# A change to a kernel

A Trainium2 kernel in Tile for eight cores. Each change is traced through the code before it is run; then its result is given, and at the end why.

## The inputs

From the reference program:

~~~python
D_MODEL = 1024
BATCH = 1
SEQ = 1024
DEPTH = 1
CHUNK = 64
Q_BLOCK = 128
EPS = 1e-6
MLSTM_HEADS = 4
MLSTM_HD = D_MODEL // MLSTM_HEADS
MLSTM_W = MLSTM_HEADS * MLSTM_HD
CONV_K = 4
DIFF_HEADS = 8
DIFF_HD = D_MODEL // (2 * DIFF_HEADS)
DIFF_W = DIFF_HEADS * 2 * DIFF_HD
RET_HEADS = 4
RET_HD = D_MODEL // RET_HEADS
RET_W = RET_HEADS * RET_HD
FFN_HIDDEN = -(-8 * D_MODEL // (3 * 256)) * 256
IN_SIZES = (MLSTM_W, MLSTM_W, MLSTM_W, MLSTM_W, MLSTM_HEADS, MLSTM_HEADS,
            DIFF_W, DIFF_W, DIFF_W,
            RET_W, RET_W, RET_W, RET_W,
            3 * D_MODEL)
N_IN = sum(IN_SIZES)
kernel_name = "hybrid_mlstm_diffattn_retention_block"
_drawn_inputs = setup_float32
def setup_float32(seed: int = 0) -> dict:
    key = jax.random.key(0)
    ks = jax.random.split(key, 16)
    f32 = jnp.float32
    def nrm(kk, shape, scale):
        return jax.random.normal(kk, shape, f32) * scale
    x = nrm(ks[0], (BATCH, SEQ, D_MODEL), 1.0)
    norm_gains = 1.0 + nrm(ks[1], (DEPTH, 4, D_MODEL), 0.05)
    w_in = nrm(ks[2], (DEPTH, D_MODEL, N_IN), D_MODEL ** -0.5)
    mlstm_conv = nrm(ks[3], (DEPTH, CONV_K, 2 * MLSTM_W), CONV_K ** -0.5)
    f_bias = jnp.broadcast_to(jnp.linspace(3.0, 6.0, MLSTM_HEADS, dtype=f32), (DEPTH, MLSTM_HEADS))
    i_bias = jnp.zeros((DEPTH, MLSTM_HEADS), f32)
    mlstm_gate_bias = jnp.stack([i_bias, f_bias], axis=1) + nrm(ks[4], (DEPTH, 2, MLSTM_HEADS), 0.1)
    diff_lambda = nrm(ks[5], (DEPTH, 4, DIFF_HD), 0.1)
    diff_subln = 1.0 + nrm(ks[6], (DEPTH, 2 * DIFF_HD), 0.05)
    w_mlstm_out = nrm(ks[7], (DEPTH, MLSTM_W, D_MODEL), MLSTM_W ** -0.5)
    w_diff_out = nrm(ks[8], (DEPTH, DIFF_W, D_MODEL), DIFF_W ** -0.5)
    w_ret_out = nrm(ks[9], (DEPTH, RET_W, D_MODEL), RET_W ** -0.5)
    w_out = nrm(ks[10], (DEPTH, D_MODEL, D_MODEL), D_MODEL ** -0.5)
    w_ffn_in = nrm(ks[11], (DEPTH, D_MODEL, 2 * FFN_HIDDEN), D_MODEL ** -0.5)
    w_ffn_out = nrm(ks[12], (DEPTH, FFN_HIDDEN, D_MODEL), FFN_HIDDEN ** -0.5)
    return {"x": x, "norm_gains": norm_gains, "w_in": w_in, "mlstm_conv": mlstm_conv,
            "mlstm_gate_bias": mlstm_gate_bias, "diff_lambda": diff_lambda,
            "diff_subln": diff_subln, "w_mlstm_out": w_mlstm_out, "w_diff_out": w_diff_out,
            "w_ret_out": w_ret_out, "w_out": w_out, "w_ffn_in": w_ffn_in,
            "w_ffn_out": w_ffn_out}
def setup_float32(seed=0):
    import zlib
    import numpy as np
    out = dict(_drawn_inputs(seed))
    spreads = {}
    factors = {}
    for name, (base, spread) in spreads.items():
        noise = np.random.default_rng([zlib.crc32(name.encode()), seed]).standard_normal(out[name].shape)
        drawn = base * np.exp(spread * noise) if base else spread * noise
        out[name] = __import__('jax').numpy.asarray(drawn.astype(out[name].dtype))
    for name, factor in factors.items():
        out[name] = (out[name] * factor).astype(out[name].dtype)
    return out
def setup_inputs():
    return {k: jnp.asarray(v).astype(jnp.bfloat16) for k, v in setup_float32(0).items()}
~~~

## The kernel

This version passes the check below.

~~~python
from contextlib import ExitStack
import ml_dtypes
import numpy as np
import concourse.bass as bass
from concourse import mybir
from concourse.kernels.custom_comms.mesh import tile_mesh_alltoall_device
from concourse.libnrt import PhysicalAddress
from concourse.replica_groups import get_dma_mask_from_physical, logical_to_physical_core_id
F32 = mybir.dt.float32
BF16 = mybir.dt.bfloat16
ALU = mybir.AluOpType
ACT = mybir.ActivationFunctionType
AX = mybir.AxisListType
D = 1024
S = 1024
P = 128
KB = D // P
NT = S // P
HID = 2816
EPS = 1e-6
GROUPS = [list(range(8))]
LAM_INIT = 0.2
NSC = 16
RT = 2.0 ** -6 / (256.0 * EPS) ** 0.5
def input_shard_spec():
    return {}
def _tables():
    sc = np.zeros((8, P, NSC), np.float32)
    for c in range(8):
        m = c < 4
        sc[c, :, 0] = 1.0 if m else 0.0
        sc[c, :, 1] = 0.0 if m else 1.0
        sc[c, :, 2] = 0.0 if m else 20.0
        sc[c, :, 3] = 0.0 if m else 8.0 * RT
        sc[c, :, 4] = 8.0 * RT if m else 0.0
        gam = 1.0 - 2.0 ** (-5.0 - (c - 4))
        sc[c, :, 5] = 0.0 if m else np.log(gam / (1.0 - gam))
        sc[c, :, 6] = 0.5 if m else 0.0
        sc[c, :, 7] = 0.0 if m else 0.5
        sc[c, :, 8] = -np.log(16.0)
        sc[c, :, 9] = 2.0 ** -6 if m else 0.0
        sc[c, :, 10] = np.log(2.0 ** -12)
    pos = np.arange(S)
    ka = np.zeros((8, 64, S), np.float32)
    qa = np.zeros((8, 64, S), np.float32)
    bd = np.zeros((8, 2, P, P), np.float32)
    q = np.arange(P)[:, None]
    k = np.arange(P)[None, :]
    for c in range(8):
        s = 2.0 ** -(c + 1)
        ka[c, 0] = s * (pos // P) * P
        ka[c, 1] = s * (pos % P)
        ka[c, 2] = 1.0
        ka[c, 3] = 1.0
        ka[c, 32] = 1.0
        qa[c, 0] = 1.0
        qa[c, 1] = 1.0
        qa[c, 2] = -s * (pos // P) * P
        qa[c, 3] = -s * (pos % P)
        cor = np.where(k > q, -2.0 * s * (k - q), 0.0)
        cor = np.where((k // 64) <= (q // 64), cor, -1e30)
        bd[c, 0] = cor
        bd[c, 1] = cor.T
    bf = ml_dtypes.bfloat16
    return sc, ka.astype(bf), qa.astype(bf), bd.astype(bf), np.eye(P).astype(bf)
def kernel(tc, ins, outs):
    nc = tc.nc
    with ExitStack() as es:
        _emit(tc, nc, ins, outs[0], es)
def _emit(tc, nc, ins, out, es):
    sc_np, ka_np, qa_np, bd_np, id_np = _tables()
    sc_d = nc.inline_tensor(sc_np)
    ka_d = nc.inline_tensor(ka_np)
    qa_d = nc.inline_tensor(qa_np)
    bd_d = nc.inline_tensor(bd_np)
    id_d = nc.inline_tensor(id_np)
    x = ins["x"][0]
    gains = ins["norm_gains"][0]
    w_in = ins["w_in"][0]
    conv = ins["mlstm_conv"][0]
    gbias = ins["mlstm_gate_bias"][0]
    dlam = ins["diff_lambda"][0]
    subln = ins["diff_subln"]
    w_outs = [ins["w_mlstm_out"][0], ins["w_diff_out"][0], ins["w_ret_out"][0]]
    w_out = ins["w_out"][0]
    w_f1 = ins["w_ffn_in"][0]
    w_f2 = ins["w_ffn_out"][0]
    pid = nc.partition_id()
    half = pid // 4
    head = pid % 4
    const = es.enter_context(tc.sbuf_pool(name="const", bufs=1))
    mem = es.enter_context(tc.sbuf_pool(name="mem", bufs=1))
    work = es.enter_context(tc.sbuf_pool(name="work", bufs=2))
    psum = es.enter_context(tc.psum_pool(name="psum", bufs=1))
    def at(kb, shape, dt, name):
        return mem.tile(shape, dt, name=name, offset=int(kb * 1024))
    turn = {"a": 0, "b": 0, "c": 0}
    def bank(kind, first, count, banks):
        n = turn[kind]
        turn[kind] += 1
        return psum.tile([P, 512 * banks], F32, name=f"ps{kind}{n}", offset=2048 * (first + n % count * banks))
    def big():
        return bank("a", 0, 2, 2)
    def single():
        return bank("c", 0, 4, 1)
    def small():
        return bank("b", 4, 4, 1)
    eng = mybir.EngineType
    es.enter_context(tc.manual_schedule(engines={eng.PE, eng.SP}))
    def cols(dst, c0, n):
        nc.sync.dma_start(out=dst, in_=w_in[:, bass.ds(c0, n)].rearrange("(k p) n -> p k n", p=P))
    xts = []
    def load_x(t):
        xt = at(131 + 2 * t, [P, D], BF16, f"x{t}")
        nc.sync.dma_start(out=xt[:], in_=x[t * P:(t + 1) * P, :])
        xts.append(xt)
    for t in range(4):
        load_x(t)
    ident = const.tile([P, P], BF16, name="ident")
    nc.scalar.dma_start(out=ident[:], in_=id_d[:, :])
    gr = const.tile([32, P], BF16, name="gr")
    nc.scalar.dma_start(out=gr[:], in_=gains.rearrange("g (k p) -> (g k) p", p=P))
    wdk = at(88.75, [P, KB, 2, P], BF16, "wdk")
    cols(wdk[:, :, 1, :], pid * 128 + 5128, 128)
    cols(wdk[:, :, 0, :], pid * 128 + 4104, 128)
    for t in range(4, NT):
        load_x(t)
    wqk = at(24, [P, KB, 2, 256], BF16, "wqk")
    lbase = pid * 256 + half * 6152
    cols(wqk[:, :, 1, :], lbase + 1024, 256)
    sc = const.tile([P, NSC], F32, name="sc")
    nc.sync.dma_start(out=sc[:], in_=sc_d[bass.ds(pid, 1), :, :].rearrange("o p n -> p (o n)"))
    cvr = const.tile([8, 256], BF16, name="cvr")
    nc.sync.dma_start(out=cvr[0:4, :], in_=conv[:, bass.ds(head * 256, 256)])
    nc.sync.dma_start(out=cvr[4:8, :], in_=conv[:, bass.ds(head * 256 + 1024, 256)])
    kaug = [at(92.75 + 2 * c, [P, S], BF16, f"kaug{c}") for c in range(2)]
    qaug = [at(96.75 + 2 * c, [P, S], BF16, f"qaug{c}") for c in range(2)]
    for c in range(2):
        lo = 64 if c == 0 else 0
        nc.sync.dma_start(out=kaug[c][lo:lo + 64, :], in_=ka_d[bass.ds(pid, 1), :, :].rearrange("o r s -> (o r) s"))
        nc.sync.dma_start(out=qaug[c][lo:lo + 64, :], in_=qa_d[bass.ds(pid, 1), :, :].rearrange("o r s -> (o r) s"))
    bd = const.tile([P, 2, P], BF16, name="bd")
    nc.sync.dma_start(out=bd[:], in_=bd_d[bass.ds(pid, 1), :, :, :].rearrange("o c p n -> p (o c) n"))
    cols(wqk[:, :, 0, :], lbase, 256)
    wvg = at(80.5, [P, KB, 516], BF16, "wvg")
    for i in range(3):
        cols(wvg[:, :, i * P:(i + 1) * P], pid * 128 + 11272 + 1024 * i, 128)
    cols(wvg[:, :, 384:512], pid * 128 + 6152, 128)
    wg = const.tile([P, KB, 8], BF16, name="wg")
    nc.sync.dma_start(out=wg[:], in_=w_in[:, 4096:4104].rearrange("(k p) n -> p k n", p=P))
    gbt = const.tile([P, 8], BF16, name="gbt")
    nc.sync.dma_start(out=gbt[:], in_=gbias.rearrange("a o -> (a o)").partition_broadcast(P))
    wvo = at(32, [P, KB, 2, 256], BF16, "wvo")
    cols(wvo[:, :, 0, :], lbase + 2048, 256)
    cols(wvo[:, :, 1, :], lbase + 3072, 256)
    lamt = const.tile([P, 4, 64], BF16, name="lamt")
    nc.sync.dma_start(out=lamt[:], in_=dlam.rearrange("a b -> (a b)").partition_broadcast(P))
    sub = const.tile([P, 1], BF16, name="sub")
    nc.sync.dma_start(out=sub[:], in_=subln.rearrange("o e -> e o"))
    slots = [0, 8, 16, 163, 24, 56, 64, 80.5, 32, 40, 48, 72, 155, 131, 139, 147]
    ring = []
    for b in (0, 2, 1):
        ring += [(w_outs[b], n * 512, 512) for n in range(2)]
    ring += [(w_out, n * 512, 512) for n in range(2)]
    for c0 in range(0, HID, 512):
        ring += [(w_f1, c0, min(512, HID - c0)), (w_f1, HID + c0, min(512, HID - c0))]
    nk2 = HID // P
    for k0 in range(0, nk2, 4):
        ring.append((None, k0, min(4, nk2 - k0)))
    wr = []
    def issue(upto):
        while len(wr) < min(upto, len(ring)):
            n = len(wr)
            w, c0, wd = ring[n]
            t = at(slots[n % len(slots)], [P, KB * 512], BF16, f"wr{n}")
            if w is None:
                v = t[:].rearrange("p (k n) -> p k n", n=1024)
                nc.sync.dma_start(out=v[:, 0:wd, :], in_=w_f2[c0 * P:(c0 + wd) * P, :].rearrange("(k p) n -> p k n", p=P))
            else:
                v = t[:].rearrange("p (k n) -> p k n", n=512)
                nc.sync.dma_start(out=v[:, :, 0:wd], in_=w[:, c0:c0 + wd].rearrange("(k p) n -> p k n", p=P))
            wr.append(v)
    used = [0]
    def done(n):
        used[0] += n
        if used[0] > 2:
            issue(len(slots) + used[0])
    issue(4)
    g1b = const.tile([P, D], BF16, name="g1b")
    nc.sync.dma_start(out=g1b[:], in_=gains[1, :].partition_broadcast(P))
    g3b = const.tile([P, D], BF16, name="g3b")
    nc.sync.dma_start(out=g3b[:], in_=gains[3, :].partition_broadcast(P))
    xo = const.tile([P, D], BF16, name="xo")
    nc.sync.dma_start(out=xo[:], in_=x[bass.ds(pid * P, P), :])
    mhalf = const.tile([P, 8], F32, name="mhalf")
    ones = const.tile([P, P], F32, name="ones")
    tri = const.tile([P, P], F32, name="tri")
    idf = const.tile([P, P], F32, name="idf")
    vd = at(100.75, [P, NT, 132], BF16, "vd")
    nm = at(102.875, [P, NT, P], BF16, "nm")
    gT = const.tile([P, 32], F32, name="gT")
    hT = at(40, [P, KB, S], BF16, "hT")
    ss = const.tile([P, NT], F32, name="ss")
    def rsqrt(dst, src, scale, eps_):
        n = src.shape[-1]
        nc.vector.tensor_scalar(dst, src, scale, eps_, ALU.mult, ALU.add)
        nc.gpsimd.tensor_tensor(dst, dst, mhalf[:, 0:n], ALU.pow)
    CUT = 528
    ssv = const.tile([P, NT], F32, name="ssv")
    diag = at(70, [P, NT, P], BF16, "diag")
    def sq(t):
        jk = at(60 + 2 * (t % 4), [P, D], BF16, f"junk{t}")
        nc.scalar.activation(jk[:, CUT:D], xts[t][:, CUT:D], ACT.Square, scale=D ** -0.5, accum_out=ss[:, t:t + 1])
        nc.vector.tensor_tensor_reduce(
            out=jk[:, 0:CUT], in0=xts[t][:, 0:CUT], in1=xts[t][:, 0:CUT], scale=1.0 / D, scalar=EPS,
            op0=ALU.mult, op1=ALU.add, accum_out=ssv[:, t:t + 1])
    def norm_x(a, e):
        nc.gpsimd.tensor_add(ss[:, a:e], ss[:, a:e], ssv[:, a:e])
        nc.gpsimd.tensor_tensor(ss[:, a:e], ss[:, a:e], mhalf[:, 0:e - a], ALU.pow)
    def diag_x(t, on_act=False):
        if on_act:
            nc.scalar.mul(diag[:, t, :], ident[:], ss[:, t:t + 1])
        else:
            nc.vector.tensor_scalar(diag[:, t, :], ident[:], ss[:, t:t + 1], None, ALU.mult)
    def tr_x(g):
        for k in range(KB):
            ps = small()
            for j in range(4):
                t = g * 4 + j
                nc.tensor.matmul(ps[:, j * P:(j + 1) * P], xts[t][:, k * P:(k + 1) * P], diag[:, t, :], start=True, stop=True)
            dst = hT[:, k, g * 512:(g + 1) * 512]
            if k % 2 == 1:
                nc.scalar.mul(dst, ps[:], gT[:, k:k + 1])
            else:
                nc.vector.tensor_scalar(dst, ps[:], gT[:, k:k + 1], None, ALU.mult)
    def proj_half(ps, w, n):
        for k in range(KB):
            nc.tensor.matmul(ps, w(k), hT[:, k, n * 512:(n + 1) * 512], start=(k == 0), stop=(k == KB - 1))
    def diff_qk(n, which):
        sl_ = slice(n * 512, (n + 1) * 512)
        ps = small()
        proj_half(ps[:], lambda k: wdk[:, k, which, :], n)
        if which == 1:
            nc.scalar.copy(kaug[0][0:64, sl_], ps[0:64, :])
            nc.vector.tensor_copy(kaug[1][64:128, sl_], ps[64:128, :])
        else:
            nc.scalar.mul(qaug[0][0:64, sl_], ps[0:64, :], 0.125)
            nc.vector.tensor_scalar(qaug[1][64:128, sl_], ps[64:128, :], 0.125, None, ALU.mult)
    def warm(n, w, r):
        ps = small()
        for _ in range(n):
            nc.tensor.matmul(ps[:, 0:512], w, r, start=True, stop=True)
    with tc.manual_schedule(engines={eng.Activation, eng.DVE, eng.Pool}):
        nc.gpsimd.memset(mhalf[:], -0.5)
        nc.gpsimd.memset(nm[:], 0.0)
        nc.gpsimd.memset(ones[:], 1.0)
        nc.gpsimd.memset(vd[:, :, 128:132], 1.0)
        nc.gpsimd.affine_select(out=tri[:], in_=ones[:], pattern=[[1, P]], compare_op=ALU.is_ge,
                                fill=0.0, base=0, channel_multiplier=-1)
        nc.gpsimd.tensor_copy(idf[:], ident[:])
        gps = small()
        gpsb = gps[:].bitcast(BF16)
        warm(5, nm[:, 0, :], nm[:, 0:4, :].rearrange("p a b -> p (a b)"))
        nc.tensor.transpose(gpsb[:, 0:32], gr[:], ident[0:32, 0:32])
        warm(7, nm[:, 0, :], nm[:, 0:4, :].rearrange("p a b -> p (a b)"))
        sq(0)
        sq(1)
        sq(2)
        norm_x(0, 3)
        sq(3)
        norm_x(3, 4)
        nc.vector.tensor_copy(gT[:], gpsb[:, 0:32])
        for t in range(4):
            diag_x(t, t == 2)
        tr_x(0)
        sq(4)
        sq(5)
        diff_qk(0, 1)
        sq(6)
        sq(7)
        norm_x(4, 8)
        diff_qk(0, 0)
        for t in range(4, 8):
            diag_x(t)
    gi = const.tile([P, NT, 2], F32, name="gi")
    bias = const.tile([P, 2], F32, name="bias")
    lf = const.tile([P, NT], F32, name="lf")
    lt = const.tile([P, NT], F32, name="lt")
    pre = const.tile([P, NT + 1], F32, name="pre")
    Fc = const.tile([P, NT], F32, name="Fc")
    uc = const.tile([P, NT], F32, name="uc")
    ub = const.tile([P, NT], F32, name="ub")
    mc = const.tile([P, NT], F32, name="mc")
    enm = const.tile([P, NT], F32, name="enm")
    c8 = const.tile([NT, P], F32, name="c8")
    pm = const.tile([P, NT + 1], F32, name="pm")
    tl = const.tile([P, NT], F32, name="tl")
    Mb = at(121, [P, S], F32, "Mb")
    one = ones[:, 0:1]
    nc.gpsimd.tensor_copy(wvg[:, :, 512:513], wg[:, :, bass.ds(head, 1)])
    nc.gpsimd.tensor_copy(wvg[:, :, 513:514], wg[:, :, bass.ds(head + 4, 1)])
    for i in range(2):
        nc.gpsimd.tensor_copy(bias[:, i:i + 1], gbt[:, bass.ds(head + 4 * i, 1)])
    nc.gpsimd.tensor_scalar(bias[:], bias[:], sc[:, 0:1], None, ALU.mult)
    nc.gpsimd.tensor_add(bias[:, 1:2], bias[:, 1:2], sc[:, 5:6])
    nc.gpsimd.memset(pre[:, 0:1], 0.0)
    nc.gpsimd.memset(pm[:, 0:1], 0.0)
    rows = {}
    def row_a():
        nc.vector.tensor_scalar(lf[:], gi[:, :, 1], sc[:, 0:1], bias[:, 1:2], ALU.mult, ALU.add)
        nc.scalar.activation(lt[:], lf[:], ACT.Abs)
        nc.scalar.activation(lt[:], lt[:], ACT.Exp, scale=-1.0)
        nc.scalar.activation(lt[:], lt[:], ACT.Ln, bias=1.0)
        nc.vector.scalar_tensor_tensor(out=lf[:], in0=lf[:], scalar=0.0, in1=lt[:], op0=ALU.min, op1=ALU.subtract)
        nc.vector.tensor_tensor_scan(out=pre[:, 1:NT + 1], data0=one.to_broadcast([P, NT]), data1=lf[:], initial=0.0,
                                     op0=ALU.mult, op1=ALU.add)
        nc.vector.tensor_scalar(uc[:], gi[:, :, 0], sc[:, 0:1], bias[:, 0:1], ALU.mult, ALU.add)
    def row_b():
        ps = small()
        nc.tensor.matmul(ps[:, 0:NT], tri[:], lf[:], start=True, stop=False)
        nc.tensor.matmul(ps[:, 0:NT], ones[:], pre[:, 0:NT], start=False, stop=True)
        nc.vector.tensor_sub(uc[:], uc[:], ps[:, 0:NT])
        nc.vector.tensor_copy(Fc[:], ps[:, 0:NT])
    def row_c():
        ps = small()
        nc.tensor.matmul(ps[0:NT, 0:P], uc[:], idf[:], start=True, stop=True)
        nc.vector.tensor_tensor_scan(out=c8[:], data0=one[0:NT].to_broadcast([NT, P]), data1=ps[0:NT, 0:P], initial=0.0,
                                     op0=ALU.mult, op1=ALU.max)
        nc.vector.tensor_scalar(ub[:], uc[:], -float(np.log(16.0)), None, ALU.add)
    c3 = const.tile([72, P], BF16, name="c3")
    id3 = const.tile([72, NT], BF16, name="id3")
    cr = const.tile([NT, P], F32, name="cr")
    nc.gpsimd.memset(c3[:], 0.0)
    nc.gpsimd.tensor_add(id3[:], ident[0:72, 0:8], ident[0:72, 32:40])
    nc.gpsimd.tensor_add(id3[:], id3[:], ident[0:72, 64:72])
    def row_split():
        nc.vector.tensor_copy(c3[0:8, :], c8[:])
        nc.vector.tensor_sub(cr[:], c8[:], c3[0:8, :])
        nc.vector.tensor_copy(c3[32:40, :], cr[:])
        nc.vector.tensor_copy(c3b[:], cr[:])
        nc.vector.tensor_sub(cr[:], cr[:], c3b[:])
        nc.vector.tensor_copy(c3[64:72, :], cr[:])
    c3b = const.tile([NT, P], BF16, name="c3b")
    def row_d():
        mb = [small(), small()]
        for j in range(NT):
            nc.tensor.matmul(mb[j // 4][:, j % 4 * P:(j % 4 + 1) * P], id3[:, j:j + 1].to_broadcast([72, P]), c3[:], start=True, stop=True)
        ps = small()
        nc.tensor.matmul(ps[:, 0:NT], c8[:], idf[0:NT, 0:NT], start=True, stop=True)
        mv = [m[:].rearrange("p (j n) -> p j n", n=P) for m in mb]
        for n in range(2):
            nc.vector.tensor_copy(tl[:, n * 4:n * 4 + 4], mv[n][:, :, P - 1])
        nc.vector.tensor_tensor_scan(out=pm[:, 1:NT + 1], data0=tl[:], data1=tl[:], initial=0.0, op0=ALU.max, op1=ALU.max)
        for n in range(2):
            nc.vector.tensor_tensor(Mb[:, n * 512:(n + 1) * 512].rearrange("p (j n) -> p j n", n=P), mv[n],
                                    pm[:, n * 4:n * 4 + 4].unsqueeze(2).to_broadcast([P, 4, P]), ALU.max)
        nc.vector.tensor_tensor(mc[:], ps[:, 0:NT], pm[:, 0:NT], ALU.max)
        nc.vector.tensor_add(mc[:], mc[:], Fc[:])
        nc.scalar.activation(enm[:], mc[:], ACT.Exp, scale=-2.0, bias=sc[:, 10:11])
    taps = const.tile([P, 2, 2, 4], F32, name="taps")
    cps = small()
    cpsb = cps[:].bitcast(BF16)
    for h in range(2):
        nc.tensor.transpose(cpsb[:, h * 8:(h + 1) * 8], cvr[:, h * P:(h + 1) * P], ident[0:8, 0:8])
    nc.vector.tensor_scalar(taps[:].rearrange("p a b c -> p (a b c)"), cpsb[:, 0:16], sc[:, 6:7], None, ALU.mult)
    nc.vector.tensor_scalar(taps[:, :, :, 3], taps[:, :, :, 3], sc[:, 7:8], None, ALU.add)
    lp = const.tile([P, 2, 64], F32, name="lp")
    nc.gpsimd.tensor_mul(lp[:], lamt[:, 0:4:2, :], lamt[:, 1:4:2, :])
    ls = const.tile([P, 2], F32, name="ls")
    nc.vector.reduce_sum(ls[:], lp[:], AX.X)
    nc.scalar.activation(ls[:], ls[:], ACT.Exp)
    nlam = const.tile([P, 1], F32, name="nlam")
    nc.vector.tensor_scalar(nlam[:], ls[:, 1:2], ls[:, 0:1], -LAM_INIT, ALU.subtract, ALU.add)
    sub8 = const.tile([P, 1], F32, name="sub8")
    nc.vector.tensor_scalar(sub8[:], sub[:], 1.0 - LAM_INIT, None, ALU.mult)
    lin = {}
    def lin_qk(b, h, ns=(0, 1)):
        if 0 in ns:
            raw = at(72 + 2.25 * h, [P, S + 4], BF16, f"raw{b}{h}")
            nc.gpsimd.memset(raw[:, 0:4], 0.0)
            lin[b, h] = raw, at(56 + 4 * h, [P, S], F32, f"acc{b}{h}")
        raw, acc = lin[b, h]
        for n in ns:
            ps = small()
            proj_half(ps[:], lambda k: wqk[:, k, b, h * P:(h + 1) * P], n)
            nc.scalar.copy(raw[:, 4 + n * 512:516 + n * 512], ps[:])
            nc.scalar.mul(acc[:, n * 512:(n + 1) * 512], ps[:], taps[:, h, b, 3:4])
        if 1 not in ns:
            return
        for j in range(3):
            nc.vector.scalar_tensor_tensor(out=acc[:], in0=raw[:, j + 1:j + 1 + S], scalar=taps[:, h, b, j:j + 1],
                                           in1=acc[:], op0=ALU.mult, op1=ALU.add)
        lin[b, h] = acc
    def lin_act(b, h):
        acc = lin[b, h]
        th = at(64 + 4 * h, [P, S], F32, f"th{b}{h}")
        nc.scalar.activation(th[:], acc[:], ACT.Tanh, scale=sc[:, 0:1], bias=sc[:, 2:3])
        dst = at(104.875 + 4 * b + 2 * h, [P, S], BF16, f"lin{b}{h}")
        nc.vector.scalar_tensor_tensor(out=dst[:], in0=th[:], scalar=1.0, in1=acc[:], op0=ALU.add, op1=ALU.mult)
        lin[b, h] = dst
    tgs = at(156, [P, NT, 384], BF16, "tgs")
    def vd_gates(t):
        pg, pv = small(), small()
        for k in range(KB):
            h = hT[:, k, t * P:(t + 1) * P]
            nc.tensor.matmul(pg[:, 0:384], h, wvg[:, k, 0:384], start=(k == 0), stop=(k == KB - 1))
            nc.tensor.matmul(pv[:, 0:130], h, wvg[:, k, 384:514], start=(k == 0), stop=(k == KB - 1))
        nc.vector.tensor_copy(vd[:, t, 0:P], pv[:, 0:128])
        nc.vector.tensor_copy(gi[:, t, :], pv[:, 128:130])
        nc.scalar.activation(tgs[:, t, :], pg[:, 0:384], ACT.Tanh, scale=0.5)
    vl = at(112.875, [P, NT, 260], BF16, "vl")
    nc.vector.tensor_copy(vl[:, :, 256:257], sc[:, 9:10].to_broadcast([P, NT, 1]))
    og = at(117, [P, NT, 256], BF16, "og")
    vops = {}
    def lin_vo_half(t, g):
        if g == 0:
            vops[t] = small()
        ps = vops[t]
        for k in range(g * 4, g * 4 + 4):
            nc.tensor.matmul(ps[:], hT[:, k, t * P:(t + 1) * P], wvo[:, k, :, :].rearrange("p a b -> p (a b)"),
                             start=(k == 0), stop=(k == KB - 1))
        if g == 0:
            return
        nc.scalar.copy(vl[:, t, 0:256], ps[:, 0:256])
        tz = at(76.5 + t % 2, [P, 256], F32, f"tz{t}")
        nc.scalar.activation(tz[:], ps[:, 256:512], ACT.Tanh, scale=0.5)
        zz = at(78.5 + t % 2, [P, 256], F32, f"zz{t}")
        nc.vector.tensor_scalar(zz[:], ps[:, 256:512], sc[:, 3:4], sc[:, 4:5], ALU.mult, ALU.add)
        nc.vector.scalar_tensor_tensor(out=og[:, t, :], in0=tz[:], scalar=1.0, in1=zz[:], op0=ALU.add, op1=ALU.mult)
    mrow = [96, 32]
    def row_max(i, c):
        ps = big()
        w = (i + 1) * P
        for n in range(0, w, 512):
            e = min(n + 512, w)
            last = e == w
            nc.tensor.matmul(ps[:, n:e], qaug[c][:, i * P:(i + 1) * P], kaug[c][:, n:e], start=True, stop=not last)
            if last:
                nc.tensor.matmul(ps[:, i * P:w], ident[:], bd[:, 0, :], start=False, stop=True)
        nc.vector.tensor_reduce(nm[:, i, mrow[c]:mrow[c] + 1], ps[:, 0:w], AX.X, ALU.max, negate=True)
    def max_rows(g):
        ps = small()
        for j in range(4):
            nc.tensor.matmul(ps[:, j * P:(j + 1) * P], nm[:, g * 4 + j, :], ident[:], start=True, stop=True)
        nc.vector.tensor_copy(qaug[0][96:97, g * 512:(g + 1) * 512], ps[96:97, :])
        nc.scalar.copy(qaug[1][32:33, g * 512:(g + 1) * 512], ps[32:33, :])
    def chunks(j):
        a = j * P
        r = []
        while a < S:
            e = min(S, (a // 512 + 1) * 512)
            r.append((a, e))
            a = e
        return r
    poff = [0.25 * sum(NT - i for i in range(j)) for j in range(NT)]
    pd = [[None] * NT, [None] * NT]
    pl = [None] * NT
    late = [False]
    def score_bank(j):
        if j < 4:
            return big(), 0
        return (single() if late[0] else small()), 512
    def diff_scores(j, c):
        ps, o = score_bank(j)
        for a, e in chunks(j):
            first = a == j * P
            nc.tensor.matmul(ps[:, a - o:e - o], kaug[c][:, j * P:(j + 1) * P], qaug[c][:, a:e], start=True, stop=not first)
            if first:
                nc.tensor.matmul(ps[:, a - o:a - o + P], ident[:], bd[:, 1, :], start=False, stop=True)
        pd[c][j] = at(131 + 9 * c + poff[j], [P, S - j * P], BF16, f"pd{c}_{j}")
        nc.scalar.activation(pd[c][j][:], ps[:, j * P - o:S - o], ACT.Exp)
    def lin_scores(j):
        ps, o = score_bank(j)
        for a, e in chunks(j):
            for h in range(2):
                nc.tensor.matmul(ps[:, a - o:e - o], lin[1, h][:, j * P:(j + 1) * P], lin[0, h][:, a:e], start=(h == 0), stop=(h == 1))
        wt = at(158 + 2 * (j % 2), [P, S], BF16, f"wt{j}")
        dg = work.tile([P, P], F32, name="dg")
        nc.vector.tensor_scalar(dg[:], Mb[:, j * P:(j + 1) * P], uc[:, j:j + 1], 0.0, ALU.subtract, ALU.max)
        nc.scalar.activation(dg[:], dg[:], ACT.Exp, scale=-1.0, bias=sc[:, 8:9])
        nc.gpsimd.affine_select(out=wt[:, j * P:(j + 1) * P], in_=dg[:], pattern=[[1, P]], compare_op=ALU.is_ge,
                                fill=0.0, base=0, channel_multiplier=-1)
        if j < NT - 1:
            nc.scalar.activation(wt[:, (j + 1) * P:S], Mb[:, (j + 1) * P:S], ACT.Exp, scale=-1.0, bias=ub[:, j:j + 1])
        pl[j] = at(149 + poff[j], [P, S - j * P], BF16, f"pl{j}")
        nc.vector.tensor_mul(pl[j][:], ps[:, j * P - o:S - o], wt[:, j * P:S])
    sd = at(125, [P, NT, P], BF16, "sd")
    oa = at(88.75, [P, NT, P], F32, "oa")
    so_d = const.tile([P, NT], F32, name="so_d")
    dparts = {}
    def diff_values(i):
        ps = single()
        for c in range(2):
            for j in range(i + 1):
                nc.tensor.matmul(ps[:, c * 256:c * 256 + 129], pd[c][j][:, (i - j) * P:(i - j + 1) * P], vd[:, j, 0:129],
                                 start=(j == 0), stop=(j == i))
        rr = work.tile([P, 2], F32, name=f"rr{i % 2}")
        nc.vector.reciprocal(rr[:], ps[:, 0:512].rearrange("p (c n) -> p c n", c=2)[:, :, 128])
        o1 = work.tile([P, P], F32, name=f"o1{i % 2}")
        nc.vector.tensor_scalar(rr[:, 1:2], rr[:, 1:2], nlam[:], None, ALU.mult)
        nc.scalar.mul(o1[:], ps[:, 256:384], rr[:, 1:2])
        dparts[i] = (ps, rr, o1)
    def diff_fin(i):
        ps, rr, o1 = dparts[i]
        nc.vector.scalar_tensor_tensor(out=oa[:, i, :], in0=ps[:, 0:128], scalar=rr[:, 0:1], in1=o1[:], op0=ALU.mult, op1=ALU.add)
        jk = work.tile([P, P], BF16, name="jk2")
        nc.scalar.activation(jk[:], oa[:, i, :], ACT.Square, accum_out=so_d[:, i:i + 1])
    hds = [None] * 4
    def diff_norm(g):
        s2 = slice(g * 2, g * 2 + 2)
        rsqrt(so_d[:, s2], so_d[:, s2], 1.0 / P, EPS)
    def diff_scale(g):
        hd = work.tile([P, 2, P], BF16, name=f"hd{g % 2}")
        for d in range(2):
            nc.scalar.mul(hd[:, d, :], oa[:, g * 2 + d, :], so_d[:, g * 2 + d:g * 2 + d + 1])
        hds[g] = hd
    def diff_transpose(g):
        tp = single()
        tpb = tp[:].bitcast(BF16)
        for j in range(2):
            nc.tensor.transpose(tpb[:, j * P:(j + 1) * P], hds[g][:, j, :], ident[:])
        nc.vector.tensor_scalar(sd[:, g * 2:g * 2 + 2, :].rearrange("p a b -> p (a b)"), tpb[:, 0:256], sub8[:], None, ALU.mult)
    sl = at(127, [P, NT, 256], BF16, "sl")
    hms = [None] * NT
    parts = {}
    def lin_values(i):
        ps = small()
        for j in range(i + 1):
            nc.tensor.matmul(ps[:, 0:257], pl[j][:, (i - j) * P:(i - j + 1) * P], vl[:, j, 0:257],
                             start=(j == 0), stop=(j == i))
        dn = work.tile([P, 1], F32, name="dn")
        nc.vector.tensor_scalar(dn[:], ps[:, 256:257], ps[:, 256:257], enm[:, i:i + 1], ALU.mult, ALU.max)
        jk = work.tile([P, 256], BF16, name="jk3")
        so = work.tile([P, 1], F32, name=f"so2{i % 2}")
        nc.scalar.activation(jk[:], ps[:, 0:256], ACT.Square, scale=RT, accum_out=so[:])
        nc.gpsimd.tensor_add(so[:], so[:], dn[:])
        nc.gpsimd.tensor_tensor(so[:], so[:], mhalf[:, 0:1], ALU.pow)
        parts[i] = (ps, so)
    def lin_fin(i):
        ps, so = parts[i]
        hm = const.tile([P, 256], BF16, name=f"hm{i % 4}")
        nc.vector.scalar_tensor_tensor(out=hm[:], in0=ps[:, 0:256], scalar=so[:], in1=og[:, i, :], op0=ALU.mult, op1=ALU.mult)
        hms[i] = hm
    def lin_transpose(i):
        tp = single()
        tpb = tp[:].bitcast(BF16)
        for d in range(2):
            for h in range(2):
                o = (d * 2 + h) * P
                nc.tensor.transpose(tpb[:, o:o + P], hms[i + d][:, h * P:(h + 1) * P], ident[:])
        nc.scalar.copy(sl[:, i:i + 2, :].rearrange("p a b -> p (a b)"), tpb[:, 0:512])
    rd = const.tile([P, 8, P], BF16, name="rd")
    rl = const.tile([P, 8, 256], BF16, name="rl")
    tgr = const.tile([P, 8, 384], BF16, name="tgr")
    gate = const.tile([1, 8], BF16, name="gate")
    if True:
        lin_qk(1, 0, (0,))
        with tc.manual_schedule(engines={eng.Activation, eng.DVE}):
            tr_x(1)
        diff_qk(1, 1)
        diff_qk(1, 0)
        lin_qk(1, 0, (1,))
        vd_gates(0)
        lin_act(1, 0)
        row_max(0, 0)
        vd_gates(1)
        row_max(0, 1)
        lin_qk(1, 1)
        row_max(1, 0)
        vd_gates(2)
        lin_act(1, 1)
        row_max(1, 1)
        vd_gates(3)
        row_max(2, 0)
        row_max(2, 1)
        lin_qk(0, 0)
        row_max(3, 0)
        vd_gates(4)
        lin_act(0, 0)
        row_max(3, 1)
        vd_gates(5)
        row_max(4, 0)
        lin_qk(0, 1)
        issue(5)
        max_rows(0)
        row_max(4, 1)
        vd_gates(6)
        lin_act(0, 1)
        row_max(5, 0)
        vd_gates(7)
        row_a()
        tile_mesh_alltoall_device(tc, tgr[:], tgs[:], replica_groups=GROUPS)
        issue(8)
        row_max(5, 1)
        lin_vo_half(0, 0)
        row_max(6, 0)
        lin_vo_half(0, 1)
        row_max(6, 1)
        lin_vo_half(1, 0)
        row_max(7, 0)
        lin_vo_half(1, 1)
        row_max(7, 1)
        row_b()
        lin_vo_half(2, 0)
        max_rows(1)
        lin_vo_half(2, 1)
        row_c()
        row_split()
        lin_vo_half(3, 0)
        diff_scores(0, 0)
        row_d()
        lin_vo_half(3, 1)
        diff_scores(0, 1)
        for t in range(4, 8):
            if t > 4:
                lin_scores(2 * (t - 5) + 1)
            lin_vo_half(t, 0)
            diff_scores(t - 3, 0)
            diff_scores(t - 3, 1)
            lin_vo_half(t, 1)
            lin_scores(2 * (t - 4))
        lin_scores(7)
        issue(12)
        late[0] = True
        hs = ExitStack()
        heads = hs.enter_context(tc.collective(replica_groups=GROUPS, shared_outs=[rl[:], rd[:]], sems=2))
        A2A = "R P S F -> S P R F"
        hs.enter_context(tc.manual_schedule(engines={eng.Activation, eng.DVE, eng.Pool}))
        lin_values(0)
        diff_scores(5, 0)
        diff_scores(5, 1)
        lin_values(1)
        diff_scores(6, 0)
        diff_scores(6, 1)
        lin_values(2)
        lin_fin(0)
        diff_scores(7, 0)
        diff_scores(7, 1)
        lin_values(3)
        lin_fin(1)
        diff_values(0)
        lin_values(4)
        lin_fin(2)
        lin_transpose(0)
        diff_fin(0)
        lin_values(5)
        lin_fin(3)
        diff_values(1)
        lin_values(6)
        lin_fin(4)
        diff_fin(1)
        lin_transpose(2)
        lin_values(7)
        lin_fin(5)
        diff_values(2)
        lin_transpose(4)
        lin_fin(6)
        diff_fin(2)
        diff_values(3)
        lin_fin(7)
        diff_values(4)
        lin_transpose(6)
        heads.remote_dma_broadcast_einops(rl[:], sl[:], remote_sem=heads.sems[0], rearrange=A2A)
        diff_norm(0)
        diff_fin(3)
        diff_norm(1)
        diff_scale(0)
        diff_fin(4)
        diff_values(5)
        diff_scale(1)
        diff_fin(5)
        diff_norm(2)
        diff_values(6)
        diff_transpose(0)
        diff_fin(6)
        diff_values(7)
        diff_transpose(1)
        diff_scale(2)
        diff_fin(7)
        diff_norm(3)
        heads.wait_inc(heads.sems[0], 16, acquire=[rl[:]])
        nc.sync.dma_start(out=gate[:], in_=rl[0:1, 0, 0:8])
        issue(13)
        diff_scale(3)
        yb = at(92.75, [P, 3, D], BF16, "yb")
        yT = at(98.75, [P, KB, P], BF16, "yT")
        def branch(b, lhs, w0, between=None):
            for n in range(2):
                w = wr[w0 + n]
                ps = small()
                for k in range(KB):
                    if between and (n, k) in between:
                        between[n, k]()
                    nc.tensor.matmul(ps[:], lhs(k), w[:, k, :], start=(k == 0), stop=(k == KB - 1))
                done(1)
                nc.vector.scalar_tensor_tensor(
                    out=yb[:, b, n * 512:(n + 1) * 512].rearrange("p (c n) -> p c n", n=P),
                    in0=tgr[:, n * 4:n * 4 + 4, b * P:(b + 1) * P], scalar=1.0,
                    in1=ps[:].rearrange("p (c n) -> p c n", n=P), op0=ALU.add, op1=ALU.mult)
                if b == 2:
                    c = slice(n * 512, (n + 1) * 512)
                    nc.vector.tensor_add(yb[:, 0, c], yb[:, 0, c], yb[:, 2, c])
        def diff_end():
            diff_transpose(3)
            heads.remote_dma_broadcast_einops(rd[:], sd[:], remote_sem=heads.sems[1], rearrange=A2A)
            heads.wait_inc(heads.sems[1], 16, acquire=[rd[:]])
            nc.sync.dma_start(out=gate[:], in_=rd[0:1, 0, 0:8])
            issue(len(slots) + used[0])
        branch(0, lambda k: rl[:, k // 2, (k % 2) * P:(k % 2 + 1) * P], 0, {(1, 0): lambda: diff_transpose(2)})
        branch(2, lambda k: rl[:, 4 + k // 2, (k % 2) * P:(k % 2 + 1) * P], 2, {(0, 1): diff_end})
        hs.close()
        branch(1, lambda k: rd[:, k, :], 4)
        for n in range(2):
            ps = small()
            for kk in range(4):
                k = n * 4 + kk
                for m, b in enumerate((0, 1)):
                    nc.tensor.matmul(ps[:, kk * P:(kk + 1) * P], yb[:, b, k * P:(k + 1) * P], ident[:], start=(m == 0), stop=(m == 1))
            f = nc.scalar.mul if n == 0 else nc.vector.tensor_scalar_mul
            f(yT[:, n * 4:(n + 1) * 4, :].rearrange("p a b -> p (a b)"), ps[:], 0.5)
        njk = [0]
        def sumsq(dst, src, eng):
            njk[0] += 1
            jk = at(100.75 + njk[0] % 4, [P, 512], BF16, f"jks{njk[0]}")[:, 0:src.shape[-1]]
            if eng == 0:
                nc.scalar.activation(jk, src, ACT.Square, accum_out=dst)
            else:
                nc.vector.tensor_tensor_reduce(out=jk, in0=src, in1=src, scale=1.0, scalar=0.0, op0=ALU.mult, op1=ALU.add, accum_out=dst)
        def rstd(parts, name):
            r = work.tile([P, 1], F32, name=name)
            nc.vector.tensor_scalar(r[:], parts[:, 0:1], 1.0 / D, EPS, ALU.mult, ALU.add)
            for i in range(1, parts.shape[-1]):
                nc.vector.tensor_scalar(r[:], parts[:, i:i + 1], 1.0 / D, r[:], ALU.mult, ALU.add)
            nc.gpsimd.tensor_tensor(r[:], r[:], mhalf[:, 0:1], ALU.pow)
            return r
        x1 = at(104.875, [P, D], F32, "x1o")
        h2T = at(110.875, [P, KB, P], BF16, "h2To")
        yg = at(118.5, [P, D], BF16, "ygo")
        dr = at(120.5, [P, P], BF16, "dr")
        s1 = work.tile([P, 2], F32, name="s1")
        s2 = work.tile([P, 2], F32, name="s2")
        yps = []
        order = es.enter_context(ExitStack())
        order.enter_context(tc.manual_schedule(engines={eng.Activation, eng.DVE, eng.Pool}))
        for n in range(2):
            w = wr[6 + n]
            ps = small()
            yps.append(ps)
            for k in range(KB):
                nc.tensor.matmul(ps[:], yT[:, k, :], w[:, k, :], start=(k == 0), stop=(k == KB - 1))
            done(1)
            sumsq(s1[:, n:n + 1], ps[:], 0)
            if n == 0:
                nc.vector.tensor_mul(yg[:, 0:512], ps[:], g1b[:, 0:512])
        r1 = rstd(s1, "r1")
        nc.vector.tensor_mul(yg[:, 512:1024], yps[1][:], g1b[:, 512:1024])
        nc.vector.tensor_scalar(dr[:], ident[:], r1[:], None, ALU.mult)
        xps = [small(), small()]
        for k in range(KB):
            nc.tensor.matmul(xps[k // 4][:, k % 4 * P:(k % 4 + 1) * P], xo[:, k * P:(k + 1) * P], ident[:], start=(k % 4 == 0), stop=False,
                             skip_group_check=True)
        warm(3, ident[:], g1b[:, 0:512])
        for n in range(2):
            for kk in range(4):
                k = n * 4 + kk
                nc.tensor.matmul(xps[n][:, kk * P:(kk + 1) * P], yg[:, k * P:(k + 1) * P], dr[:], start=False, stop=(kk == 3),
                                 skip_group_check=True)
        nc.vector.tensor_mul(h2T[:, 0:4, :], xps[0][:].rearrange("p (k n) -> p k n", n=P),
                             gT[:, 16:20].unsqueeze(2).to_broadcast([P, 4, P]))
        for kk in range(4):
            nc.scalar.mul(h2T[:, 4 + kk, :], xps[1][:, kk * P:(kk + 1) * P], gT[:, 20 + kk:21 + kk])
        for n in range(2):
            c = slice(n * 512, (n + 1) * 512)
            nc.vector.scalar_tensor_tensor(out=x1[:, c], in0=yg[:, c], scalar=r1[:], in1=xo[:, c], op0=ALU.mult, op1=ALU.add)
            sumsq(s2[:, n:n + 1], x1[:, c], 0)
        r2 = rstd(s2, "r2")
        r2h = work.tile([P, 1], F32, name="r2h")
        nc.vector.tensor_scalar(r2h[:], r2[:], 0.5, None, ALU.mult)
        r2q = work.tile([P, 1], F32, name="r2q")
        nc.vector.tensor_mul(r2q[:], r2h[:], r2[:])
        order.close()
        fT = at(112.875, [P, nk2, P], BF16, "fTo")
        pend = []
        def ffn_transpose(bank=small):
            f, k0, nb = pend.pop(0)
            tp = bank()
            tpb = tp[:].bitcast(BF16)
            for j in range(nb):
                nc.tensor.transpose(tpb[:, j * P:(j + 1) * P], f[:, j * P:(j + 1) * P], ident[:])
            nc.scalar.copy(fT[:, k0:k0 + nb, :].rearrange("p a b -> p (a b)"), tpb[:, 0:nb * P])
        c0 = 0
        while c0 < HID:
            n = min(512, HID - c0)
            ib_ = c0 // 512
            wa, wu = wr[8 + 2 * ib_], wr[9 + 2 * ib_]
            ps = big()
            if c0 == 0:
                warm(3, ident[:], g1b[:, 0:512])
            for k in range(KB):
                nc.tensor.matmul(ps[:, 0:n], h2T[:, k, :], wa[:, k, 0:n], start=(k == 0), stop=(k == KB - 1))
            for k in range(KB):
                if k == 4 and pend and c0 + 512 < HID:
                    ffn_transpose()
                nc.tensor.matmul(ps[:, 512:512 + n], h2T[:, k, :], wu[:, k, 0:n], start=(k == 0), stop=(k == KB - 1))
            done(2)
            th = at(124.5 + 2 * (ib_ % 2), [P, 512], F32, f"fth{ib_}")
            nc.scalar.activation(th[:, 0:n], ps[:, 0:n], ACT.Tanh, scale=r2h[:])
            nc.vector.scalar_tensor_tensor(out=th[:, 0:n], in0=th[:, 0:n], scalar=1.0, in1=ps[:, 0:n], op0=ALU.add, op1=ALU.mult)
            f = at(128.5 + ib_ % 2, [P, 512], BF16, f"ff{ib_}")
            nc.vector.scalar_tensor_tensor(out=f[:, 0:n], in0=th[:, 0:n], scalar=r2q[:], in1=ps[:, 512:512 + n], op0=ALU.mult, op1=ALU.mult)
            pend.append((f, c0 // P, n // P))
            c0 += n
        w2 = wr[20:26]
        res = at(122.5, [P, D], BF16, "reso")
        s3 = work.tile([P, 3], F32, name="s3")
        fg = at(92.75, [P, D], F32, "fgo")
        cuts = [(0, 512), (512, 768), (768, 1024)]
        ffps = [small() for _ in cuts]
        def f2(n, k0, k1):
            a, e = cuts[n]
            for k in range(k0, k1):
                nc.tensor.matmul(ffps[n][:, 0:e - a], fT[:, k, :], w2[k // 4][:, k % 4, a:e], start=(k == 0), stop=(k == nk2 - 1))
        f2(0, 0, 8)
        ffn_transpose(single)
        f2(0, 8, 16)
        f2(1, 0, 8)
        f2(0, 16, 20)
        ffn_transpose(single)
        f2(1, 8, 16)
        f2(0, 20, nk2)
        f2(1, 16, nk2)
        f2(2, 0, nk2)
        def scaled(n):
            a, e = cuts[n]
            nc.vector.tensor_mul(fg[:, a:e], ffps[n][:, 0:e - a], g3b[:, a:e])
        for n, (a, e) in enumerate(cuts):
            sumsq(s3[:, n:n + 1], ffps[n][:, 0:e - a], 0)
            if n < 2:
                scaled(n)
        r3 = rstd(s3, "r3")
        scaled(2)
        for n in range(2):
            c = slice(n * 512, (n + 1) * 512)
            nc.vector.scalar_tensor_tensor(out=res[:, c], in0=fg[:, c], scalar=r3[:], in1=x1[:, c], op0=ALU.mult, op1=ALU.add)
    halves = [slice(n * 512, (n + 1) * 512) for n in range(2)]
    ev0 = [at(r, [P, 512], BF16, f"every{r}") for r in range(7)]
    ev1 = [at(7, [P, 3, 512], BF16, "every7"), at(10, [P, 4, 512], BF16, "every8")]
    order = (1, 2, 4, 5, 6, 3, 7)
    def land(r, n):
        if n == 0:
            return ev0[r - 1][:]
        return ev1[0][:, r - 1, :] if r < 4 else ev1[1][:, r - 4, :]
    with tc.collective(replica_groups=GROUPS, shared_outs=[e[:] for e in ev0 + ev1], sems=14) as cc:
        for arm in tc.SwitchCoreId([eng.Pool]):
            rank = arm.logical % 8
            first = arm.logical - rank
            core = [logical_to_physical_core_id(first + r, arm.node_id_4, trn_type="TRN2") for r in range(8)]
            assert core[rank] == arm.pa.phys, (core, rank, arm.pa.phys)
            mask = [get_dma_mask_from_physical(core[r], core[0]) for r in range(8)]
            if rank == 0:
                cc.wait_entry_barrier(synchronizes=[e[:] for e in ev0 + ev1])
                for n in range(2):
                    for r in order if n == 0 else range(1, 8):
                        cc.wait_inc(cc.sems[2 * r - 2 + n], mask[r].bit_count(), acquire=[land(r, n)])
            else:
                to = PhysicalAddress.from_phys(core[0], node_id=arm.node_id_4)
                for n in range(2):
                    cc.remote_dma(land(rank, n), res[:, halves[n]], remote_sem=cc.sems[2 * rank - 2 + n], pid=to.pnc,
                                  routing_id=to.rid, dma_engine_mask=mask[rank])
    with tc.If(pid == 0):
        nc.sync.dma_start(out=out[0, 0:P, halves[0]], in_=res[:, halves[0]])
        for i, r in enumerate(order):
            e = nc.scalar if i % 2 == 0 else nc.sync
            e.dma_start(out=out[0, r * P:(r + 1) * P, halves[0]], in_=land(r, 0))
        nc.sync.dma_start(out=out[0, 0:P, halves[1]], in_=res[:, halves[1]])
        nc.scalar.dma_start(out=out[0, P:4 * P, halves[1]].rearrange("(r p) f -> p r f", p=P), in_=ev1[0][:])
        nc.sync.dma_start(out=out[0, 4 * P:S, halves[1]].rearrange("(r p) f -> p r f", p=P), in_=ev1[1][:])
~~~

## The check

Each version is built for the chip and then run in the instruction-level simulator with its race detector on. The run must end, and the outputs must be finite and agree with the reference within bounds. A version can fail by a data race, a semaphore race, a deadlock, NaN or inf, wrong values, a read of memory that it has not written, or a refusal by the build. The simulator fills memory that was never written with NaN and refuses most reads of bytes that still belong to an earlier tile. Tile gives a tile its slot at its first write; tiles of one tag take their slots in the order in which the code first writes them, while other ready work may be reordered; a deadlock over slots is found when the kernel is built.

## Change 1, to the kernel above

~~~diff
--- before.py
+++ after.py
@@ -273,15 +273,13 @@
         for t in range(4):
             diag_x(t, t == 2)
         tr_x(0)
-        sq(4)
-        sq(5)
+        for t in range(4, 8):
+            sq(t)
+        norm_x(4, 8)
         diff_qk(0, 1)
-        sq(6)
-        sq(7)
-        norm_x(4, 8)
-        diff_qk(0, 0)
         for t in range(4, 8):
             diag_x(t)
+        diff_qk(0, 0)
     gi = const.tile([P, NT, 2], F32, name="gi")
     bias = const.tile([P, 2], F32, name="bias")
     lf = const.tile([P, NT], F32, name="lf")
@@ -374,17 +372,22 @@
     sub8 = const.tile([P, 1], F32, name="sub8")
     nc.vector.tensor_scalar(sub8[:], sub[:], 1.0 - LAM_INIT, None, ALU.mult)
     lin = {}
-    def lin_qk(b, h, ns=(0, 1)):
+    def lin_qk(b, h, ns=(0, 1), defer=None):
         if 0 in ns:
             raw = at(72 + 2.25 * h, [P, S + 4], BF16, f"raw{b}{h}")
             nc.gpsimd.memset(raw[:, 0:4], 0.0)
             lin[b, h] = raw, at(56 + 4 * h, [P, S], F32, f"acc{b}{h}")
         raw, acc = lin[b, h]
         for n in ns:
-            ps = small()
-            proj_half(ps[:], lambda k: wqk[:, k, b, h * P:(h + 1) * P], n)
-            nc.scalar.copy(raw[:, 4 + n * 512:516 + n * 512], ps[:])
-            nc.scalar.mul(acc[:, n * 512:(n + 1) * 512], ps[:], taps[:, h, b, 3:4])
+            ps = (big() if len(ns) == 1 and n == 0 else small())[:, 0:512]
+            proj_half(ps, lambda k: wqk[:, k, b, h * P:(h + 1) * P], n)
+            def store(n=n, ps=ps):
+                nc.scalar.copy(raw[:, 4 + n * 512:516 + n * 512], ps)
+                nc.scalar.mul(acc[:, n * 512:(n + 1) * 512], ps, taps[:, h, b, 3:4])
+            if defer is not None:
+                defer.append(store)
+            else:
+                store()
         if 1 not in ns:
             return
         for j in range(3):
@@ -554,9 +557,11 @@
     tgr = const.tile([P, 8, 384], BF16, name="tgr")
     gate = const.tile([1, 8], BF16, name="gate")
     if True:
-        lin_qk(1, 0, (0,))
+        later = []
+        lin_qk(1, 0, (0,), later)
         with tc.manual_schedule(engines={eng.Activation, eng.DVE}):
             tr_x(1)
+        later.pop()()
         diff_qk(1, 1)
         diff_qk(1, 0)
         lin_qk(1, 0, (1,))
@@ -585,7 +590,6 @@
         max_rows(0)
         row_max(4, 1)
         vd_gates(6)
-        lin_act(0, 1)
         row_max(5, 0)
         vd_gates(7)
         row_a()
@@ -595,22 +599,23 @@
         lin_vo_half(0, 0)
         row_max(6, 0)
         lin_vo_half(0, 1)
+        lin_act(0, 1)
         row_max(6, 1)
         lin_vo_half(1, 0)
         row_max(7, 0)
+        row_b()
         lin_vo_half(1, 1)
         row_max(7, 1)
-        row_b()
         lin_vo_half(2, 0)
+        row_c()
+        row_split()
         max_rows(1)
         lin_vo_half(2, 1)
-        row_c()
-        row_split()
-        lin_vo_half(3, 0)
         diff_scores(0, 0)
         row_d()
+        lin_vo_half(3, 0)
+        diff_scores(0, 1)
         lin_vo_half(3, 1)
-        diff_scores(0, 1)
         for t in range(4, 8):
             if t > 4:
                 lin_scores(2 * (t - 5) + 1)
~~~

### Trace

1. The diff in order.
 - Prologue: `sq(6)`, `sq(7)` and `norm_x(4, 8)` move before `diff_qk(0, 1)`, and `diag_x(4..7)` before `diff_qk(0, 0)`. Buffers: junk at 60–68, `ss`, `ssv`, `diag`, PSUM banks 4–7.
 - `lin_qk`: for `len(ns) == 1 and n == 0` the PSUM tile comes from `big()`, and the evacuation may go through `defer`.
 - Call site: the store for `lin_qk(1, 0, (0,))` runs after `tr_x(1)`.
 - `lin_act(0, 1)` moves from before `row_max(5, 0)` to after `lin_vo_half(0, 1)`, past `issue(8)`. Bytes: acc 60–64, th 68–72, lin 106.875–108.875.
 - `row_b`, `row_c`, `row_split`, `max_rows(1)`, `row_d`, `diff_scores(0, 1)` and `lin_vo_half(3, ·)` are reordered. Bank kinds a and b change sequence.

2. Prologue: can the manual queues of ACT, DVE and Pool close a cycle? ACT runs its `tr_x(0)` evacuations, four Squares, then `nc.scalar.copy(kaug[0]...)`. DVE runs its evacuations, four `tensor_tensor_reduce`, the `kaug[1]` copy, four diag writes, then the `qaug[1]` write. Pool adds `ssv` to `ss[:, 4:8]` after both. Each DVE diag write waits on Pool, which waits only on Squares that precede every `diff_qk` evacuation. The two `diff_qk` products read `hT` columns 0–511, complete after `tr_x(0)`. Junk tiles 4–7 reuse the bytes of junk 0–3, whose writers precede on the same queues. No edge points back.

3. Is `ss[:, 4:8]` complete before the power? Columns 4, 5, 6, 7 each get an `accum_out` from `sq(t)` on ACT, and `ssv` from DVE, all four written before `norm_x(4, 8)`. `diag[:, 4..7, :]` are written before `tr_x(1)` reads them. Values are those of the earlier order.

4. The `big()` tile. Turn "a" is 0 at this first call, so the tile covers banks 0–1 and `[:, 0:512]` is bank 0. `proj_half` writes it with eight matmuls, `start` at k=0, one bank, legal. `row_max(0, 0)` then takes n=1, banks 2–3, and `row_max(0, 1)` takes n=2, banks 0–1, waiting for the two ACT reads in `store`. Those reads depend on the projection alone, which is ahead on PE. All later kind-a tiles shift parity by one; only two alternate, and each is released by its own reduce or Exp.

5. The deferred closure. `store(n=n, ps=ps)` binds its values, while `raw` and `acc` are locals that exist at `later.pop()()`. `taps` is written before. Pool's memset writes `raw[:, 0:4]`; store writes columns 4–515; the later call `(1,)` uses `small()`, stores 516–1027, and then runs the three taps. Every byte the taps read is written. In the non-deferred calls `len(ns)` is 2, so `small()` stays. While the store waits, `tr_x(1)` rotates eight tiles through banks 4–7, and bank 0 belongs to none of them. ScalarE reading PSUM in bank 0 beside TensorE writing banks 4–7 meets the Trainium skill's PSUM page, which allows different banks at once.

6. PSUM kind b around the row work. Call the tile of `lin_vo_half(0, 0)` k. Then vo 1 is k+1, `row_b` k+2, vo 2 k+3, `row_c` k+4, `max_rows(1)` k+5, `row_d` k+6, k+7, k+8, vo 3 k+9. Does a request wait on a tile whose finishing matmul comes later on PE?
 - k+4 reuses k: vo(0, 1) is past.
 - k+5 reuses k+1: vo(1, 1) is past.
 - k+7 reuses k+3: `lin_vo_half(2, 1)` stands before `diff_scores(0, 0)` and `row_d`, so it is past.
 - k+9 reuses k+5, freed by the two `qaug` copies.
 All are closed by PE's written order.

7. Data order there. `row_b` reads `lf` and `pre` from `row_a`, emitted earlier. `row_c` writes `c8` and `row_split` reads it; `row_d` comes after. `max_rows(1)` needs `nm` rows 4–7; `row_max(7, 1)` precedes it. `diff_scores(0, 0)` reads `qaug` row 96 over all 1024 columns, and `max_rows(1)` now stands before it. `lin_scores(0)` comes after `lin_act(0, 1)` and `row_d`, so `lin[0, 1]` is already the bf16 tile there. Nothing is consumed unwritten.

8. The move past `issue(8)`. `slots[5]` is 56 and `slots[6]` is 64; each ring tile is 8 KiB, so wr5 covers 56–64 and wr6 covers 64–72. acc01 lies at 60–64 and th01 at 68–72. The code now writes wr5 and wr6 before the reads of acc01 and the first write of th01. Is acc01 overwritten before the Tanh reads it? A tile's release depends on all its accessors, including the later Tanh and `scalar_tensor_tensor`. So wr5's DMA waits for `lin_act(0, 1)`.

9. Does that wait close a circle? SP is under manual order: wr4, wr5, wr6, wr7. wr5 waits for acc01; acc01 waits for the Tanh that writes th01. If th01 had to wait for wr6, a cycle would follow: wr6 is behind wr5 on SP. However, a slot is taken at the first write. wr6 cannot make its first write while wr5 is held, so bytes 68–72 are unclaimed once th11 is released. th01 and wr6 have different names, hence no shared tag whose order would bind them. ACT and DVE are outside a manual region here, so the Tanh may go on. After it, th01's last reader releases 68–72, acc01 is released, and wr5, wr6 and wr7 follow.

10. Does anything between need wr5–wr7 or a later SP transfer? `branch` first touches wr4 and wr5 well after the head values, and `issue(12)` is behind on SP. The Tanh needs acc01, finished from `lin_qk(0, 1)`, whose data need no later SP transfer. The all-to-all moves `tgs` to `tgr` and uses neither range. The `tz`/`zz` tiles at 76.5–80.5 do not meet 60–72. The circle stays open, provided that the claim on fixed offsets follows first writes and not code order.

11. Weighing. Races close through tile release, values are unchanged, and PSUM rotation advances. The riskiest access is the first write of `th` at 68 in the moved `lin_act(0, 1)`, which the code places after wr6 at 64–72; it closes because `slots[5]` = 56 holds SP behind acc01, so wr6 cannot claim those bytes first. Were overlapping offsets bound to code order, the build would find a deadlock; that is the main alternative. The forecast is a pass with moderate confidence.

Verdict before the run: it passes the check (chance of passing: 57 in 100).

### Result

The version deadlocked.

~~~text
concourse.bass_interp.DeadlockException: Deadlock detected!
Tile wr5_827 (needed by I-828, InstDMACopy from kernel.py::181) is waiting for a slot of tag 'offset=57344 bytes=8192 bufs=1 align_bytes=32' of pool 'mem' (bufs=1); live tiles on the bytes of that tag's free slots: acc01_726.
Tile dg_1113 (needed by I-1114, InstTensorScalarPtr from kernel.py::482) is waiting for a slot of tag 'dg' (without tag= or offset=, a tile's tag is its name) of pool 'work' (bufs=2); all of that tag's slots are held by dg_1062, dg_1075.
Tile wt2_1061 (needed by I-1066, InstActivation from kernel.py::487) is waiting for a slot of tag 'offset=161792 bytes=2048 bufs=1 align_bytes=32' of pool 'mem' (bufs=1); all of that tag's slots are held by wt0_1008.
Tile wt3_1074 (needed by I-1079, InstActivation from kernel.py::487) is waiting for a slot of tag 'offset=163840 bytes=2048 bufs=1 align_bytes=32' of pool 'mem' (bufs=1); all of that tag's slots are held by wt1_1021.
If the tiles on a line above must be live at the same time, raise bufs= for their tag or give some of them another tag.
If tiles on the same bytes must be live at the same time, give one of them other bytes, for example with offset= or a larger ring window.
Core 0, ins I-830, InstDMACopy from kernel.py::181 deadlocked waiting for instruction I-828, InstDMACopy from kernel.py::181 to start in instruction I-830
Core 0, ins I-832, InstDMACopy from kernel.py::181 deadlocked waiting for instruction I-830, InstDMACopy from kernel.py::181 to start in instruction I-832
Core 0, ins I-859, InstActivation from kernel.py::400 deadlocked waiting for instruction I-830, InstDMACopy from kernel.py::181 to start in instruction I-859
Core 0, ins I-861, InstTensorScalarPtr from kernel.py::402 deadlocked waiting for instruction I-859, InstActivation from kernel.py::400 to complete in instruction I-861
[cut]
~~~

## Trying a fix

The message has `wr5_827`, needed by I-828 at offset 57344 (56 KiB), blocked by live `acc01_726`; DMA I-830 waits for I-828, and activation I-859 waits for I-830. Tiles overlapping by offset keep their first writes in program order. Moving `lin_act(0, 1)` below `issue(8)` puts wr6 (64–72) before `th01` (68–72). Thus acc01 (60–64) waits for its Tanh, the Tanh likely for wr6, wr6 for wr5 on SP, and wr5 for acc01. Step 9 rejected this circle by assuming first writes could swap. The `dg` and `wt` lines likely follow from the missing `lin[0, 1]`; the message is cut. A repair must issue both ring loads after `lin_act(0, 1)`. Moving `issue(8)` supplies that and keeps the delayed activation; no other printed load is crossed.

~~~diff
--- before.py
+++ after.py
@@ -595,5 +595,4 @@
         row_a()
         tile_mesh_alltoall_device(tc, tgr[:], tgs[:], replica_groups=GROUPS)
-        issue(8)
         row_max(5, 1)
         lin_vo_half(0, 0)
@@ -601,4 +600,5 @@
         lin_vo_half(0, 1)
         lin_act(0, 1)
+        issue(8)
         row_max(6, 1)
         lin_vo_half(1, 0)
~~~

With the patch, `th01` precedes wr6 in the code and both final readers of acc01 precede wr5, so neither offset wait points back through SP. The wr7 load at 80.5 still follows `vd_gates(7)`, and `issue(12)` stays behind all three loads. The remaining risk is a second fault hidden by this deadlock, in the shifted PSUM order or the row work; counting those tiles finds no circle, so a pass is likely. Chance of passing: 87 in 100.

The patched version passed the check.

The pass confirms that the circle is gone and that the feared second fault does not appear in this check; nothing was run on a chip. The patch cures the fault and keeps the delayed `lin_act(0, 1)`, but gives up the earlier place of wr7, whose bytes do not meet `acc01`. "A repair must issue both ring loads after" is too strong: giving `th01` bytes free of wr6 would also open the circle. The wait of the Tanh for wr6, called "likely" there, is borne out by a printed line: activation I-859 of `kernel.py::400`, the Tanh of `lin_act`, waits for I-830, the ring load after wr5. Only the link to the `dg` and `wt` lines rests on left-out lines.

## Why change 1 failed

The deciding rule is that of tiles placed by offset which overlap, Tile keeps the first writes in program order, whatever their names and sizes, and each waits for the last use of the tiles written earlier on its bytes. In the kernel before the change, `lin_act(0, 1)` stood before `issue(8)`, so the first write of `th01` and the last reads of `acc01` both came ahead of the ring loads on those bytes.

On a chip. The build stops while the instructions are being ordered, so no program exists and nothing reaches a chip.

On a chip. The build stops while the instructions are being ordered, so no program exists and nothing reaches a chip.

The trace in hindsight. Step 9 went wrong. Step 8 had the right bytes and the right first wait, and step 9 asked the right question, then closed it with "th01 and wr6 have different names, hence no shared tag whose order would bind them." Every `mem` tile gets `offset=int(kb * 1024)`, and overlap of the bytes is what binds such tiles. Taking a slot at first write does not free `th01` from its written place behind wr6.

Step 10 admitted that its closure depended on whether fixed offsets follow code order, and step 11 named this deadlock as the alternative. Both leaned to the pass without a supporting line, and step 11 repeated the false closure with "so wr6 cannot claim those bytes first".

The pass of the patched version contradicts none of the closures of steps 2 to 7, though some side claims are too broad. In step 2, Pool does not wait "only on Squares": `norm_x(4, 8)` also reads `ssv` from the DVE reduces, which likewise precede the `diff_qk` evacuations. In step 4, the reads in `store` do not depend on "the projection alone": `nc.scalar.mul` also reads `taps`, which step 5 rightly has written before. Also in step 4, kind-a tiles are also released by the `tensor_mul` of `lin_scores` and by the FFN's Tanh and products, not only by a reduce or Exp. In step 5, `lin_qk(1, 0, (1,))` is a non-deferred call with `len(ns)` of 1, and it keeps `small()` because `n` is 1.

To carry over. When a call that uses fixed-offset tiles is moved past a load or any other first write of such tiles, list the bytes of the tiles on both sides. Treat overlapping tiles as bound to the written order of their first writes, whatever their names, and look for a circle through these waits, the data and any manual queue order.
